# A change to a kernel

A Trainium2 kernel in Tile. Each change is traced through the code before it is run; then its result is given, and at the end why.

## The inputs

From the reference program:

~~~python
D_MODEL = 1024
BATCH = 1
SEQ = 1024
DEPTH = 1
CHUNK = 64
N_META = 16
ATTN_HEADS = 8
ATTN_HEAD_DIM = 64
ATTN_WIDTH = ATTN_HEADS * ATTN_HEAD_DIM
Q_BLOCK = 128
SSM_WIDTH = 512
SSM_GROUP = 16
SSM_GROUPS = SSM_WIDTH // SSM_GROUP
SSM_STATE = 64
D_FF = 2816
CONV_WIDTH = 3
RMS_EPS = 1e-6
SPLITS = (ATTN_WIDTH, 2 * ATTN_WIDTH, 3 * ATTN_WIDTH, 3 * ATTN_WIDTH + ATTN_HEADS,
          3 * ATTN_WIDTH + ATTN_HEADS + SSM_WIDTH)
IN_WIDTH = 3 * ATTN_WIDTH + ATTN_HEADS + SSM_WIDTH + 2 * D_MODEL
kernel_name = "hybrid_fox_s5_convffn_meta"
_drawn_inputs = setup_inputs
def setup_inputs(seed: int = 0) -> dict:
    key = jax.random.key(seed)
    ks = jax.random.split(key, 24)
    f32 = jnp.float32
    n = lambda k, shape, s: jax.random.normal(k, shape, f32) * s
    L = DEPTH
    log_dt = jax.random.uniform(ks[13], (L, SSM_GROUPS), f32, math.log(1e-3), math.log(1e-1))
    lam_im = jnp.broadcast_to(math.pi * jnp.arange(SSM_STATE, dtype=f32), (L, SSM_GROUPS, SSM_STATE))
    return {
        "x": jax.random.normal(ks[0], (BATCH, SEQ, D_MODEL), f32),
        "meta_tokens": n(ks[1], (N_META, D_MODEL), 1.0),
        "norm_mix_g": 1.0 + n(ks[2], (L, D_MODEL), 0.02),
        "w_in": n(ks[3], (L, D_MODEL, IN_WIDTH), D_MODEL ** -0.5),
        "b_forget": 2.0 + n(ks[4], (L, ATTN_HEADS), 0.5),
        "w_attn_out": n(ks[5], (L, ATTN_WIDTH, D_MODEL), ATTN_WIDTH ** -0.5),
        "ssm_lambda_re": -0.5 + n(ks[6], (L, SSM_GROUPS, SSM_STATE), 0.01),
        "ssm_lambda_im": lam_im + n(ks[7], (L, SSM_GROUPS, SSM_STATE), 0.01),
        "ssm_b_re": n(ks[8], (L, SSM_GROUPS, SSM_STATE, SSM_GROUP), (2 * SSM_GROUP) ** -0.5),
        "ssm_b_im": n(ks[9], (L, SSM_GROUPS, SSM_STATE, SSM_GROUP), (2 * SSM_GROUP) ** -0.5),
        "ssm_c_re": n(ks[10], (L, SSM_GROUPS, SSM_GROUP, SSM_STATE), SSM_STATE ** -0.5),
        "ssm_c_im": n(ks[11], (L, SSM_GROUPS, SSM_GROUP, SSM_STATE), SSM_STATE ** -0.5),
        "ssm_d": n(ks[12], (L, SSM_WIDTH), 1.0),
        "ssm_log_dt": log_dt,
        "w_glu": n(ks[14], (L, SSM_WIDTH, 2 * D_MODEL), SSM_WIDTH ** -0.5),
        "w_o": n(ks[15], (L, D_MODEL, D_MODEL), D_MODEL ** -0.5),
        "norm_ffn_g": 1.0 + n(ks[16], (L, D_MODEL), 0.02),
        "w_ffn_up": n(ks[17], (L, D_MODEL, 2 * D_FF), D_MODEL ** -0.5),
        "ffn_conv_w": n(ks[18], (L, CONV_WIDTH, 2 * D_FF), CONV_WIDTH ** -0.5),
        "ffn_conv_b": n(ks[19], (L, 2 * D_FF), 0.01),
        "w_ffn_down": n(ks[20], (L, D_FF, D_MODEL), D_FF ** -0.5),
        "norm_final_g": 1.0 + n(ks[21], (D_MODEL,), 0.02),
    }
def setup_inputs(seed=0):
    import zlib
    import numpy as np
    out = dict(_drawn_inputs(seed))
    spreads = {}
    factors = {'norm_mix_g': 6.29,
     'ssm_lambda_re': 8.0,
     'ssm_lambda_im': 2.953,
     'ssm_b_re': 4.144,
     'ssm_b_im': 4.179,
     'ssm_c_re': 4.199,
     'ssm_c_im': 4.172,
     'ssm_log_dt': 3.037,
     'norm_ffn_g': 4.012,
     'ffn_conv_b': 8.0,
     'norm_final_g': 2.747}
    for name, (base, spread) in spreads.items():
        noise = np.random.default_rng([zlib.crc32(name.encode()), seed]).standard_normal(out[name].shape)
        drawn = base * np.exp(spread * noise) if base else spread * noise
        out[name] = __import__('jax').numpy.asarray(drawn.astype(out[name].dtype))
    for name, factor in factors.items():
        out[name] = (out[name] * factor).astype(out[name].dtype)
    return out
~~~

## The kernel

This version passes the check below. Parts that the changes do not touch are left out, as marked.

~~~python
import math
from contextlib import ExitStack
import concourse.bass as bass
import concourse.tile as tile
from concourse import mybir
from concourse.masks import make_identity
from concourse._compat import with_exitstack
F = mybir.dt.float32
R = mybir.dt.float32r
I32 = mybir.dt.int32
BF = mybir.dt.bfloat16
AF = mybir.ActivationFunctionType
ALU = mybir.AluOpType
AX = mybir.AxisListType
PSUM = bass.MemoryType.PSUM
DRAM = bass.MemoryType.DRAM
P = 128
D = 1024
KD = D // P
META = 16
SEQ = 1024
L = META + SEQ
H = 8
DH = 64
AW = H * DH
SW = 512
G = 32
GC = 16
NS = 64
DFF = 2816
NFF = DFF // P
EPS = 1e-6
T0 = META - 2
LQ = L - T0
CH = 8
NCH = L // CH
GQ = G // 4
BLK = [(0, 272), (272, 384), (656, 384)]
QBLK = [(0, 342), (342, 342), (684, 342)]
TILES = [(0, META)] + [(META + P * i, P) for i in range(SEQ // P)]
@with_exitstack
def block_kernel(ctx, tc, x, meta, g1, w_q, w_k, w_v, w_f, w_u, w_g, b_f, w_ao, lam_d, bw_d, cw_d,
# ... lines 43 to 46 left out
    V, S, GP, PE, SY = nc.vector, nc.scalar, nc.gpsimd, nc.tensor, nc.sync
    def pool(stack, name, bufs=1, side=None, **k):
        return stack.enter_context(
            tc.tile_pool(name=name, bufs=bufs, side=side, reuse_waits="tile", **k))
# ... lines 51 to 56 left out
    def mm_ps():
        mm_n[0] += 1
        if mm_n[1] and mm_n[0] % 4 == 0:
            return po_ps()
        return pp.tile([P, 512], F, tag="mm", name="mm", bufs=3)
    def po_ps():
        return pp.tile([P, 512], F, tag="po", name="po", bufs=1)
    def s_ps(name="sp"):
        return pp.tile([P, 512], F, tag="sp", name=name, bufs=2)
    alt = [0]
    def st_ps():
        alt[0] ^= 1
        return s_ps() if alt[0] else t_ps()
    def t_ps(name="tp"):
        return pp.tile([P, 512], F, tag="tp", name=name, bufs=2)
    ident = cp.tile([P, P], F, name="ident")
    make_identity(nc, ident)
    nhalf = cp.tile([P, 1], F, name="nhalf")
    V.memset(nhalf, -0.5)
    one = cp.tile([P, 1], F, name="one")
    V.memset(one, 1.0)
    u_d = dp.tile([SW // P, P, P // GC, NCH], F, name="u_d")
    y_d = dp.tile([SW // P, P, P // GC, NCH], F, name="y_d")
    g_d = dp.tile([2 * D, LQ], F, name="g_d")
    m_d = dp.tile([D, LQ], F, name="m_d")
    f_d = dp.tile([H, L], F, name="f_d")
    l_d = dp.tile([H, L], F, name="l_d")
    o_d = dp.tile([AW, L], F, name="o_d")
    h_d = dp.tile([SEQ, D], F, name="h_d")
    a_d = dp.tile([DFF, SEQ], F, name="a_d")
    t_d = {p: dp.tile([DFF // 2, 512], F, name=f"t_d{p}") for p in (1, 2, 3, 5)}
    def stack(pl, t, n, s_=None):
        if s_ is None:
            s_ = pl.tile([P, KD, 64], R, tag="stk", name="stk")
        GP.memset(s_.bitcast(F), 0.0)
        for o, src in ((0, xhi), (32, xlo)):
            GP.tensor_copy(s_[:, :, o:o + n], src[:, :, t:t + n].bitcast(F))
        return s_
    def stacked(ps, s_, whi, wlo):
        for i in range(KD):
            PE.matmul(ps[:64], s_[:, i], whi[:, i], start=(i == 0), stop=False)
            PE.matmul(ps[:64], s_[:, i], wlo[:, i], start=False, stop=(i == KD - 1))
    def after(inst, first):
        tc.add_manual_dep(inst.ins, first.ins.name, mybir.DependencyInfo(
            mybir.DependencyClass.NoSync, mybir.DependencyReason.DATA), reason="order")
    def split_lo(eng, out_, src, hi):
        return eng.tensor_tensor(out_, src, hi.bitcast(F), ALU.subtract)
    def wchunk(src, k, eng=None, act=False, adds=False):
        raw = wp.tile([P, k, P], F, tag="raw", name="raw", padded_shape=[P, KD, P])
        ld = (GP if act else SY).dma_start(raw, src)
        if act:
            after(ld, pows[len(TILES) - 1])
        hi = wp.tile([P, k, P], R, tag="whi", name="whi", padded_shape=[P, KD, P])
        lo = wp.tile([P, k, P], R, tag="wlo", name="wlo", padded_shape=[P, KD, P])
        if act:
            S.copy(hi, raw)
        else:
            GP.tensor_scalar(hi, raw, 1.0, 0.0, ALU.mult, ALU.add)
        if adds:
            S.activation(lo, raw, AF.Copy, scale=-1.0)
            GP.dma_start(lo, src.bitcast(R), accum_op=ALU.add)
        else:
            split_lo(eng or V, lo, raw, hi)
        return hi, lo
    def dense_steps(ps, whi, wlo, ahi, alo, k):
        for i in range(k):
            yield PE.matmul(ps, whi[:, i, :], ahi[:, i], start=(i == 0), stop=False)
            yield PE.matmul(ps, whi[:, i, :], alo[:, i], start=False, stop=False)
            yield PE.matmul(ps, wlo[:, i, :], ahi[:, i], start=False, stop=(i == k - 1))
    def dense(*a):
        run(dense_steps(*a))
    def run(gen):
        for _ in gen:
            pass
    means, pows = [], []
    def norm_rows(pl, src, n, gB, xs, sq=None):
        if sq is None:
            sq = pl.tile([P, D], BF, tag="sq", name="sq")
        ss = pl.tile([P, 1], F, tag="ss", name="ss", bufs=3)
        sq_ = S.activation(sq[:n], src, AF.Square, accum_out=ss[:n])
        va = pl.tile([P, 1], F, tag="vr", name="vr", bufs=3)
        means.append(V.tensor_scalar(va[:n], ss[:n], 1.0 / D, EPS, ALU.mult, ALU.add))
        rs = pl.tile([P, 1], F, tag="rs", name="rs", bufs=3)
        pows.append(GP.tensor_tensor(rs[:n], va[:n], nhalf[:n], ALU.pow))
        scaled = V.scalar_tensor_tensor(out=xs[:n], in0=src, scalar=rs[:n], in1=gB[:n], op0=ALU.mult, op1=ALU.mult)
        return sq_, scaled
    turned, lows = [], []
    def to_feature(xs, n, dhi, dlo, col, bank=st_ps, also=None):
        cps = []
        for hf in range(2):
            tp = bank()
            t3 = tp.rearrange("p (k t) -> p k t", k=4)
            for k in range(4):
                turned.append(PE.transpose(t3[:, k, :n], xs[:n, (4 * hf + k) * P:(4 * hf + k + 1) * P], ident[:n, :n]))
            ho = dhi[:, 4 * hf:4 * hf + 4, col:col + n]
            cps.append(S.copy(ho, t3[:, :, :n]))
            lows.append(split_lo(V, dlo[:, 4 * hf:4 * hf + 4, col:col + n], t3[:, :, :n], ho))
            if also is not None:
                also(hf, t3, col, n)
        return cps
    def m_ps():
        return pp.tile([P, 512], F, tag="mm", name="mm", bufs=3)
    def parts(B, pieces, shift):
        return [(n, p0, shift + p0, [[t_[:, :, p0:p0 + n] for t_ in b] for b in B]) for p0, n in pieces]
    def seven(pl, A, kh, pieces, top, bot, one_by_one=False):
        A11, S3, S2, S1, A12, A22, S4 = A
        B11, T3, T2, T1, B21, T4, B22 = range(7)
        wide = max(p_[0] for p_ in pieces)
        st = []
        for n, l_, r_, B in pieces:
            if isinstance(pl, list):
                c1, u2, u3 = (t_[:, :n] for t_ in pl[len(st)])
            else:
                c1, u2, u3 = (pl.tile([P, wide], F, tag=tag, name=tag, bufs=2)[:, :n] for tag in ("c1", "u2", "u3"))
            st.append(dict(n=n, c1=c1, u2=u2, u3=u3, l=slice(l_, l_ + n), r=slice(r_, r_ + n), B=B))
        def prod(q, key, bank, a, b):
            joins = bank is None
            if not joins:
                q[key] = bank()[:, :q["n"]]
            ps, b = q[key], q["B"][b]
            for i in range(kh):
                bh, bl = (t_[:, i] for t_ in b)
                PE.matmul(ps, a[0][:, i], bh, start=(i == 0 and not joins), stop=False, skip_group_check=True)
                PE.matmul(ps, a[0][:, i], bl, start=False, stop=False, skip_group_check=True)
                PE.matmul(ps, a[1][:, i], bh, start=False, stop=(i == kh - 1), skip_group_check=True)
            return ps
        def add(to, a, b):
            V.tensor_tensor(to, a, b, ALU.add)
        steps = [lambda q: S.copy(q["c1"], prod(q, "a", m_ps, A11, B11)),
                 lambda q: add(q["u2"], prod(q, "b", s_ps, S2, T2), q["c1"]),
                 lambda q: S.copy(top[:, q["l"]], prod(q, "a", None, A12, B21)),
                 lambda q: add(q["u3"], prod(q, "b", None, S3, T3), q["c1"]),
                 lambda q: add(bot[:, q["r"]], prod(q, "c", t_ps, S1, T1), q["u3"]),
                 lambda q: add(bot[:, q["l"]], prod(q, "b", None, A22, T4), q["c1"]),
                 lambda q: add(top[:, q["r"]], prod(q, "c", None, S4, B22), q["u2"])]
        for step, q in ([(f_, q) for q in st for f_ in steps] if one_by_one else [(f_, q) for f_ in steps for q in st]):
            step(q)
    def weight_forms(a11, a12, a21, a22, combine, split_q):
        A11 = split_q(a11)
        s3 = combine(a11, a21, ALU.subtract)
        s2 = combine(a22, s3, ALU.subtract)
        S2, A12, S3 = split_q(s2), split_q(a12), split_q(s3)
        s4 = combine(a12, s2, ALU.subtract)
        s1 = combine(a21, a22, ALU.add)
        S1, A22, S4 = split_q(s1), split_q(a22), split_q(s4)
        return [A11, S3, S2, S1, A12, A22, S4]
    turn = [0]
    def rot():
        turn[0] += 1
        return (t_ps, s_ps, t_ps, s_ps, po_ps)[turn[0] % 5]()
    xp = pool(ctx, "feat", side="left")
    xhi = xp.tile([P, KD, L], R, name="xhi")
    xlo = xp.tile([P, KD, L], R, name="xlo")
    st_s = ExitStack()
    sp = pool(st_s, "ssm", side="left")
    st_n = ExitStack()
    n1 = pool(st_n, "norm1", side="left")
    g1B = sp.tile([P, D], F, tag="pc1", name="g1B")
    uc = {}
    uraw = [wp.tile([P, KD, P], F, tag="raw", name="uraw") for _ in range(2)]
    uraw += [sp.tile([P, KD, P], F, tag="Tm", name="uraw", bufs=2) for _ in range(2)]
    for tag, shape, n in (("U", [P, D], 2), ("ta", [P, GQ // 2, NCH], 1), ("tb", [P, GQ // 2, NCH], 1),
                          ("sm", [P, G], 1), ("usb", [P, CH, NCH], 2), *((t_, [P, CH, NCH], 1) for t_ in
                          ("pc0", "psn0", "pc1", "psn1")), ("sy", [P, D], 3), ("Gm", [P, D], 2)):
        sp.tile(shape, F, tag=tag, name=tag, bufs=n)
    def u_weights(m, behind=None):
        hi = wp.tile([P, KD, P], R, tag="whi", name="whi")
        lo = wp.tile([P, KD, P], R, tag="wlo", name="wlo")
        for j in range(2):
            sl = slice(4 * j, 4 * j + 4)
            high = S.copy(hi[:, sl], uraw[m][:, sl])
            low = split_lo(V, lo[:, sl], uraw[m][:, sl], hi[:, sl])
            if behind:
                after(high, behind[0])
                after(low, behind[1])
        uc[m] = hi, lo
    xm = sp.tile([META, D], F, tag="tq", name="xm", bufs=3)
    S.dma_start(xm, meta)
    g_row = sp.tile([1, D], F, tag="psn0", name="g_row", padded_shape=[1, CH * NCH])
    SY.dma_start(g_row, g1.unsqueeze(0))
    ones = n1.tile([1, P], F, name="ones")
    V.memset(ones, 1.0)
    for hf in range(2):
        half = slice(512 * hf, 512 * hf + 512)
        gp = st_ps()
        PE.matmul(gp, ones, g_row[:, half], start=True, stop=True)
        g_copy = V.tensor_copy(g1B[:, half], gp)
    ssm_log, ssm_loads, ssm_steps = ssm(tc, after, sp, st_ps, ident, u_d, y_d, lam_d, bw_d, cw_d, d_sk, l_dt)
    xts = [sp.tile([P, D], F, tag=tag, name="xt", bufs=n) for tag, n in (("sy", 3), ("Gm", 2), ("Wi", 2), ("U", 2))
           for _ in range(2 + (tag == "sy"))][:8]
    for i in range(8):
        SY.dma_start(xts[i], x[P * i:P * i + P])
        if i in (1, 2, 4, 6):
            m = (1, 2, 4, 6).index(i)
            SY.dma_start(uraw[m], w_u[m])
    ssm_loads()
    def keep_busy(n):
        idle = m_ps()
        for _ in range(n):
            tr = PE.transpose(idle[:, :P], ident, ident)
            if turned:
                for t_ in turned:
                    after(tr, t_)
    keep_busy(10)
    done, scales = [], []
    sq1 = sp.tile([P, D], BF, tag="psn1", name="sq")
    for i, (t, n) in enumerate(TILES):
        if i == 3:
            u_weights(0, (done[1][-1], lows[5]))
            u_weights(1, (done[2][-1], lows[5]))
        elif i == 6:
            next(ssm_steps)
            for op in ssm_log:
                after(op, scales[4])
        xt = xts[i - 1] if i else xm
        sq_, scaled = norm_rows(n1, xt[:n], n, g1B, xt, sq1)
        scales.append(scaled)
        if i == 1:
            after(scales[0], scaled)
        if i == 2:
            after(means[2], scales[0])
        if i >= 3:
            for cp_ in done[max(i - 2, 2)]:
                after(sq_, cp_)
        done.append(to_feature(xt, n, xhi, xlo, t, rot))
        if i == 1:
            for tr in turned[:8]:
                after(tr, turned[-1])
            keep_busy(4)
    st_n.close()
    ssm_tables, ssm_chain = next(ssm_steps)
    def u_proj(m0):
        us = {}
        for m in (m0, m0 + 1):
            if m not in uc:
                u_weights(m)
            us[m] = sp.tile([P, CH, NCH], F, tag="usb", name="usb", bufs=2)
        order = [(b, m) for b in BLK for m in (m0, m0 + 1)]
        for (t, n), m in order if m0 == 0 else sorted(order, key=lambda o: o[1]):
            ps = mm_ps()
            (whi, wlo), ah, al = uc[m], xhi[:, :, t:t + n], xlo[:, :, t:t + n]
            terms = [(whi, ah), (wlo, ah), (whi, al)] if t else [(whi, ah), (whi, al), (wlo, ah)]
            for q, (w_, a_) in enumerate(terms):
                for i in range(KD):
                    mm = PE.matmul(ps[:, :n], w_[:, i], a_[:, i], start=(q + i == 0), stop=(q == 2 and i == KD - 1))
            if m0 + t == 0:
                for tr in turned[24 + 8 * m:32 + 8 * m]:
                    after(tr, mm)
            S.copy(us[m][:, :, t // CH:(t + n) // CH], ps[:, :n].rearrange("p (n j) -> p j n", j=CH))
        for m in (m0, m0 + 1):
            um = u_d[m].rearrange("(j c) g n -> g c j n", c=GC)
            for g in range(P // GC):
                SY.dma_start(um[g], us[m][GC * g:GC * g + GC])
    chains = {}
    def begin(q):
        ssm_tables(q)
        chains[q] = ssm_chain(q)
        next(chains[q])
    u_proj(0)
    begin(0)
    begin(1)
    u_proj(2)
    for q in range(4):
        run(chains[q])
        if q < 2:
            begin(q + 2)
    st_g = ExitStack()
    gp_ = pool(st_g, "gates", side="right")
    okeep = {}
    def gate_chunk(i, pl, tanh):
        whi, wlo = wchunk(w_g[i], KD, GP, act=not tanh, adds=not tanh)
        if tanh:
            gs = pl.tile([P, LQ], F, tag="gs", name="gs", bufs=1)
        for t, n in QBLK:
            ps = mm_ps()
            yield from dense_steps(ps[:, :n], whi, wlo, xhi[:, :, T0 + t:T0 + t + n],
                                   xlo[:, :, T0 + t:T0 + t + n], KD)
            if tanh:
                S.activation(gs[:, t:t + n], ps[:, :n], AF.Tanh, scale=0.5)
            else:
                gs = pl.tile([P, LQ // 3], F, tag="gs", name="gs", bufs=2)
                S.activation(gs, ps[:, :n], AF.Sigmoid)
                S.dma_start(g_d[P * i:P * i + P, t:t + n], gs)
        if tanh:
            GP.tensor_scalar(gs, gs, 0.5, 0.5, ALU.mult, ALU.add)
            if pl is not gp_ and i == KD - 1:
                okeep["g"] = gs
            else:
                SY.dma_start(g_d[P * i:P * i + P], gs)
    for i in range(KD, 2 * KD):
        run(gate_chunk(i, gp_, False))
    st_g.close()
    st_s.close()
    st_f = ExitStack()
    fp = pool(st_f, "fgate", side="right")
    fraw = fp.tile([P, KD, H], F, name="fraw")
    wf = fp.tile([P, KD, 64], R, name="wf")
    bf = fp.tile([H, 1], F, name="bf")
    def forget_w():
        SY.dma_start(fraw, w_f)
        SY.dma_start(bf, b_f.unsqueeze(1))
        GP.memset(wf.bitcast(F), 0.0)
        S.copy(wf[:, :, :H], fraw)
        split_lo(V, wf[:, :, 32:32 + H], fraw, wf[:, :, :H])
    st_k = ExitStack()
    qps = [pool(st_k, "qkA", side="left")]
    def qk_tiles(pr):
        return {n: qps[pr % 2].tile([P, L], R, tag=n, name=n) for n in ("q0", "q1", "k0", "k1", "kl")}
    def project_qk(pr, t_):
        for w in range(2):
            whi, wlo = wchunk((w_q, w_k)[w][pr], KD, GP if pr else V, act=pr == 0)
            for t, n in BLK:
                ps = mm_ps()
                yield from dense_steps(ps[:, :n], whi, wlo, xhi[:, :, t:t + n], xlo[:, :, t:t + n], KD)
                s_ = slice(t, t + n)
                p0, p1 = ps[:64, :n], ps[64:, :n]
                if w == 0:
                    S.copy(t_["q0"][:64, s_], p0)
                    S.copy(t_["q1"][64:, s_], p1)
                    split_lo(V, t_["q0"][64:, s_], p0, t_["q0"][:64, s_])
                    split_lo(V, t_["q1"][:64, s_], p1, t_["q1"][64:, s_])
                else:
                    S.copy(t_["k0"][:64, s_], p0)
                    S.copy(t_["k1"][64:, s_], p1)
                    S.copy(t_["k0"][64:, s_], p0)
                    S.copy(t_["k1"][:64, s_], p1)
                    split_lo(V, t_["kl"][:64, s_], p0, t_["k0"][:64, s_])
                    split_lo(V, t_["kl"][64:, s_], p1, t_["k1"][64:, s_])
    st_z, st_k2 = ExitStack(), ExitStack()
    gz = pool(st_k2, "gated", side="left")
    zp = pool(st_z, "glu", side="left")
    TH = L // 2
    NC2 = NCH // 2
    T3, T2, T1 = ([zp.tile([P, 2, TH], R, name=f"z{i}{w}") for w in "hl"] for i in (3, 2, 1))
    zhi = zp.tile([P, 4, L], R, name="zhi")
    zlo = zp.tile([P, 4, L], R, name="zlo")
    def zblock(r, h_):
        return [t_[:, 2 * r:2 * r + 2, TH * h_:TH * h_ + TH] for t_ in (zhi, zlo)]
    def forget():
        fl_ = gz.tile([P, L], F, tag="gl", name="fl_", bufs=2)[:H]
        fx = gz.tile([P, L], F, tag="gl", name="fx", bufs=2)[:H]
        for t, n in BLK:
            ps = mm_ps()
            for i in range(KD):
                PE.matmul(ps[:64, :n], wf[:, i, :], xhi[:, i, t:t + n], start=(i == 0), stop=False)
                PE.matmul(ps[:64, :n], wf[:, i, :], xlo[:, i, t:t + n], start=False, stop=(i == KD - 1))
            S.copy(fx[:, t:t + n], ps[32:32 + H, :n])
            V.scalar_tensor_tensor(out=fl_[:, t:t + n], in0=ps[:H, :n], scalar=bf, in1=fx[:, t:t + n],
                                   op0=ALU.add, op1=ALU.add)
        SY.dma_start(l_d, fl_)
    def forget_sums():
        fl_ = gz.tile([P, L], F, tag="ms", name="fl_", bufs=2)[:H]
        fx = gz.tile([P, L], F, tag="ms", name="fx", bufs=2)[:H]
        SY.dma_start(fl_, l_d)
        V.scalar_tensor_tensor(out=fx, in0=fl_, scalar=-1.0, in1=fl_, op0=ALU.mult, op1=ALU.max)
        S.activation(fx, fx, AF.Exp, scale=-1.0)
        S.activation(fx, fx, AF.Ln, bias=one[:H])
        V.scalar_tensor_tensor(out=fx, in0=fl_, scalar=0.0, in1=fx, op0=ALU.min, op1=ALU.subtract)
        V.tensor_tensor_scan(fl_, one[:H].broadcast_to([H, L]), fx, 0.0, ALU.mult, ALU.add)
        GP.tensor_scalar(fx, fl_, -8.0, 0.0, ALU.mult, ALU.add)
        SY.dma_start(f_d, fx)
        if "f_d" in dbg:
            SY.dma_start(dbg["f_d"], fx)
    def fold(t_):
        return t_.rearrange("p (n j) -> p j n", j=CH)
    def load_z():
        zts = []
        for m in range(4):
            tag = "gl" if m % 2 else "ms"
            zt = gz.tile([P, CH, NCH], F, tag=tag, name="zt", bufs=2)
            ym = y_d[m].rearrange("(j c) g n -> g c j n", c=GC)
            for g in range(GQ):
                (GP if m == 3 and g % 2 else SY).dma_start(zt[GC * g:GC * g + GC], ym[g])
            zts.append(zt)
        for m in range(4):
            w_ = NC2 if m < 2 else NCH
            zh, zl = (fold(t_[:, m, :CH * w_]) for t_ in (zhi, zlo))
            S.copy(zh, zts[m][:, :, :w_])
            split_lo(V, zl, zts[m][:, :, :w_], zh)
        def part(r, h_, k):
            return zts[2 * r + k][:, :, NC2 * h_:NC2 * h_ + NC2]
        T4 = zblock(0, 1)
        for k in range(2):
            fa, fb = (gz.tile([P, L], F, tag="cg", name="zf", bufs=2) for _ in range(2))
            f1, f2, f3, f4 = (fold(f_[:, TH * q:TH * q + TH]) for f_ in (fa, fb) for q in range(2))
            V.tensor_tensor(f1, part(0, 1, k), part(0, 0, k), ALU.subtract)
            V.tensor_tensor(f3, part(1, 1, k), part(0, 1, k), ALU.subtract)
            V.tensor_tensor(f2, part(1, 1, k), f1, ALU.subtract)
            V.tensor_tensor(f4, part(1, 0, k), f2, ALU.subtract)
            for f_, t_ in zip((fa, fa, fb, fb), (T1, T2, T3, T4)):
                q = 0 if t_ is T1 or t_ is T3 else TH
                hi, lo = t_[0][:, k], t_[1][:, k]
                S.copy(hi, f_[:, q:q + TH])
                split_lo(V, lo, f_[:, q:q + TH], hi)
        return T4
    def glu(i):
        gs = gz.tile([P, LQ], F, tag="gl", name="gl", bufs=2, padded_shape=[P, L])
        SY.dma_start(gs, g_d[D + P * i:D + P * i + P])
        raw = wp.tile([P, KD, P], F, tag="raw", name="raw")
        for q in range(2):
            SY.dma_start(raw[:, 4 * q:4 * q + 4], w_glu[KD * q + i])
        def split_q(src):
            t_ = slots[n_used[0] % len(slots)]
            n_used[0] += 1
            S.copy(t_[:, 0], src)
            split_lo(GP if i and n_used[0] % 7 in (5, 6) else V, t_[:, 1], src, t_[:, 0])
            return t_[:, 0], t_[:, 1]
        def combine(a, b, op):
            f_ = zp.tile([P, 2, P], F, tag="sf", name="sf", bufs=2)
            (GP if i else V).tensor_tensor(f_, a, b, op)
            return f_
        A = weight_forms(raw[:, 0:2], raw[:, 2:4], raw[:, 4:6], raw[:, 6:8], combine, split_q)
        ms = gz.tile([P, L], F, tag="ms", name="ms", bufs=2)
        cg = gz.tile([P, L], F, tag="cg", name="cg", bufs=2)
        seven(zp, A, 2, parts([zblock(0, 0), T3, T2, T1, zblock(1, 0), T4, zblock(1, 1)],
                              [(0, TH // 2), (TH // 2, TH // 2)], TH), ms, cg)
        return i, gs, ms[:, T0:], cg[:, T0:]
    def gate(i, gs, ms, cg, behind=None):
        for q in range(3):
            sl = slice(342 * q, 342 * q + 342)
            sg = S.activation(cg[:, sl], cg[:, sl], AF.Sigmoid)
            if behind is not None:
                after(sg, behind)
            GP.tensor_tensor(cg[:, sl], cg[:, sl], gs[:, sl], ALU.mult)
            V.tensor_tensor(ms[:, sl], ms[:, sl], cg[:, sl], ALU.mult)
        SY.dma_start(m_d[P * i:P * i + P], ms)
# ... lines 483 to 489 left out
    slots = []
    for q in range(4):
        t_ = wp.tile([P, 2, 2, 2, P], R, tag="wlo" if q % 2 else "whi", name="ops")
        slots += [t_[:, 0], t_[:, 1]]
    t_ = zp.tile([P, 2, 2, 2, P], R, name="ops")
# ... lines 495 to 501 left out
    vt = vp.tile([P, len(TILES), H, P], R, name="vt")
# ... lines 503 to 505 left out
    wvh = wvp.tile([P, KD, AW], R, name="wvh")
    wvl = wvp.tile([P, KD, AW], R, name="wvl")
    def value_weights(q):
        if q < 2:
            raw = wp.tile([P, 2, AW], F, tag="raw", name="raw")
        else:
            raw = gz.tile([P, L], F, tag="gl" if q == 2 else "cg", name="raw", bufs=2)
            raw = raw[:, :2 * AW].rearrange("p (k m) -> p k m", k=2)
        SY.dma_start(raw, w_v[:, 2 * q:2 * q + 2])
        sl = slice(2 * q, 2 * q + 2)
        cp_ = S.copy(wvh[:, sl], raw)
        split_lo(V, wvl[:, sl], raw, wvh[:, sl])
        return cp_
    def values():
        def lead(ps, t, n):
            for i in range(KD):
                PE.matmul(ps[:n], xhi[:, i, t:t + n], wvh[:, i], start=(i == 0), stop=False)
                PE.matmul(ps[:n], xlo[:, i, t:t + n], wvh[:, i], start=False, stop=False)
            return ps
        ahead = {c: lead(mm_ps(), *TILES[c]) for c in (1, 2)}
        for c, (t, n) in [*enumerate(TILES)][1:] + [(0, TILES[0])]:
            ps = ahead.get(c) or mm_ps()
            o = ps[:n]
            if c == 0:
                stacked(ps, vstk, wvh, wvl)
                mv = wvp.tile([META, AW], F, name="mv")
# ... lines 532 to 534 left out
            else:
                if c not in ahead:
                    lead(ps, t, n)
                for i in range(KD):
                    PE.matmul(o, xhi[:, i, t:t + n], wvl[:, i], start=False, stop=(i == KD - 1))
            p3 = o.rearrange("p (h d) -> p h d", d=DH)
            S.copy(vt[:n, c, :, :DH], p3)
# ... lines 542 to 554 left out
    KS = [META + P * c for c in range(len(TILES))]
    qzero = [[ap.tile([P, P], R, name=f"qz{e}{j}") for j in range(2)] for e in range(2)]
# ... lines 557 to 559 left out
    def scores(t_, e, c, fb):
# ... lines 561 to 565 left out
        dg = kc - n
        qz = qzero[e][c % 2]
        GP.tensor_copy(qz[hr, :m_], Qs[hr, t:t + m_].bitcast(F))
        fm = ap.tile([P, P], F, tag="fm", name="fm", bufs=2)
        GP.affine_select(out=fm[:n, :n], in_=fb[:n, dg:kc], pattern=[[-1, n]],
                         compare_op=ALU.is_ge, fill=-1e30, base=0, channel_multiplier=1)
        pt = ap.tile([P, L], F, tag="pt", name="pt", bufs=4)
        mx = ap.tile([P, 4], F, tag="mx", name="mx", bufs=4)
# ... lines 574 to 588 left out
        nm = ap.tile([P, 4], F, tag="nm", name="nm", bufs=4)
# ... lines 590 to 596 left out
    def pv(h, cs, pts, ob):
# ... lines 598 to 602 left out
        def order(grp):
            return grp[::-1] if grp[-1] > cs[0] else grp
        def keys(grp):
            return P if cs[0] else TILES[grp[0]][1]
        def turn(grp):
# ... lines 608 to 619 left out
            th = ap.tile([P, 512], R, tag="th", name="th", bufs=2)
            tl = ap.tile([P, 512], R, tag="tl", name="tl", bufs=2)
# ... lines 622 to 640 left out
        ot = ap.tile([64, 256], F, tag="ot", name="ot", bufs=1)
        S.copy(ot[:, :w], po[64:, :w])
        V.tensor_tensor(ob[64 * e:64 * e + 64, :w], po[:64, :w], ot[:, :w], ALU.add)
    GA = [2, 1, 1, 3]
    SLACK = 5
    QKN = 2 * len(BLK) * 3 * KD
    GAN = len(QBLK) * 3 * KD
    HOOKS = 2 * sum(1 + (c + 1) // 2 for c in range(1, len(TILES), 2))
# ... lines 649 to 651 left out
    def fill():
        k = -(-left[0] // max(1, left[1]))
        left[1] -= 1
        anchor = marks[-SLACK] if len(marks) >= SLACK else None
        for _ in range(k):
            if left[0] > 0:
                left[0] -= 1
                mm = next(stream, None)
                if mm is not None and anchor is not None:
                    tc.add_manual_dep(mm.ins, anchor.ins.name, mybir.DependencyInfo(
                        mybir.DependencyClass.NoSync, mybir.DependencyReason.DATA), reason="spread")
                    anchor = None
    def chain_(*gens):
        for g_ in gens:
            yield from g_
    units = [((0,), e) for e in range(2)] + [((c, c + 1), e) for c in range(1, len(TILES), 2) for e in range(2)]
    mm_n[1] = False
    done = 0
    for pr in range(H // 2):
        fbs = []
        for e in range(2):
            fb = ap.tile([P, L], F, tag="fb", name="fb", bufs=2)
# ... lines 674 to 677 left out
        if not last_pair:
            qk_next = qk_tiles(pr + 1)
            gens.append(project_qk(pr + 1, qk_next))
            cnt += QKN
        for i in range(done, done + GA[pr]):
            gens.append(gate_chunk(i, ap, True))
            cnt += GAN
        done += GA[pr]
        stream = chain_(*gens)
        left[:] = [cnt, HOOKS]
# ... lines 688 to 692 left out
        def second(cs, e, pts):
            if e == 0:
                obs[cs] = ap.tile([P, 256], F, tag="ob", name="ob", bufs=1)
            pv(2 * pr + e, cs, pts, obs[cs])
            if e == 1:
                t, w = TILES[cs[0]][0], sum(TILES[c][1] for c in cs)
                if last_pair:
                    oh, ol = okeep[pr]
                    S.copy(oh[:, t:t + w], obs[cs][:, :w])
                    split_lo(V, ol[:, t:t + w], obs[cs][:, :w], oh[:, t:t + w])
                else:
                    SY.dma_start(o_d[P * pr:P * pr + P, t:t + w], obs[cs][:, :w])
# ... lines 705 to 729 left out
    def wo_half(pl, hf, rp, rtag):
        hi = pl.tile([P, KD, 512], R, name=f"woh{hf}")
        lo = pl.tile([P, KD, 512], R, name=f"wol{hf}")
        for m in range(4):
            raw = rp.tile([P, KD, P], F, tag=rtag, name="raw", bufs=1 if rtag == "wraw" else 2)
            SY.dma_start(raw, w_o[4 * hf + m])
            sl = slice(P * m, P * m + P)
            S.copy(hi[:, :, sl], raw)
            split_lo(V, lo[:, :, sl], raw, hi[:, :, sl])
        return hi, lo
    st_m = ExitStack()
    mg = pool(st_m, "mergein", side="left")
    for m in (1, 2):
        of = mg.tile([P, LQ], F, tag="mi", name="of", bufs=2)
        S.dma_start(of, o_d[P * m:P * m + P, T0:])
        okeep[m] = mg.tile([P, LQ], R, name=f"ohi{m}"), mg.tile([P, LQ], R, name=f"olo{m}")
        S.copy(okeep[m][0], of)
        split_lo(V, okeep[m][1], of, okeep[m][0])
    def side_loads(i):
        ga = None
        if i < KD - 1:
            ga = mg.tile([P, LQ], F, tag="ga", name="ga", bufs=2)
            SY.dma_start(ga, g_d[P * i:P * i + P])
        mi = mg.tile([P, LQ], F, tag="mi", name="mi", bufs=2)
        SY.dma_start(mi, m_d[P * i:P * i + P])
        return ga, mi
    side = side_loads(0)
    for mm in gate_chunk(KD - 1, mg, True):
        tc.add_manual_dep(mm.ins, marks[-1].ins.name, mybir.DependencyInfo(
            mybir.DependencyClass.NoSync, mybir.DependencyReason.DATA), reason="reserve")
    os_ = [(m, *(o[:, -LQ:] for o in okeep[m])) for m in (0, 3, 1, 2)]
    for i in range(KD):
# ... lines 762 to 771 left out
        V.tensor_tensor(mi, mi, ga, ALU.add)
        S.copy(xhi[:, i, T0:], mi)
        split_lo(GP, xlo[:, i, T0:], mi, xhi[:, i, T0:])
        if i == 1:
            wo = [wo_half(wop, 0, mg, "wraw")]
    st_m.close()
    st_k.close()
    if "mhi" in dbg:
        SY.dma_start(dbg["mhi"], xhi[:, :, T0:].bitcast(F)); SY.dma_start(dbg["mlo"], xlo[:, :, T0:].bitcast(F))
    QP = 256
    KH = KD // 2
    st_t = ExitStack()
    tl = pool(st_t, "tleft", side="left")
    SLOT = KH * (QP + 2)
    def slot(tag, n, name, dt=F):
        return tl.tile([P, n], dt, tag=tag, name=name, padded_shape=[P, SLOT])
# ... lines 788 to 795 left out
    g2B = n2.tile([P, D], F, name="g2B")
# ... lines 797 to 800 left out
    def wo_tile(hf, c, t, n):
# ... lines 802 to 805 left out
        if c == 0:
            stacked(ps, hstk, woh, wol)
            ml = n2.tile([2, 512], F, tag="xs", name="ml", bufs=2, padded_shape=[2, D])
            S.copy(ml, ps[32:32 + n])
            V.tensor_tensor(dst[:, sl], ml, dst[:, sl], ALU.add)
        else:
            for i in range(KD):
                PE.matmul(ps, xhi[:, i, t:t + n], woh[:, i], start=(i == 0), stop=False)
                PE.matmul(ps, xhi[:, i, t:t + n], wol[:, i], start=False, stop=False)
                PE.matmul(ps, xlo[:, i, t:t + n], woh[:, i], start=False, stop=(i == KD - 1))
        V.tensor_tensor(dst[:, sl], ps[:n], dst[:, sl], ALU.add)
        return dst
# ... lines 818 to 824 left out
    cwt = fc.tile([P, 4, 2 * NFF], F, name="cwt")
    SY.dma_start(cwt, cwt_d)
    def cwc(j, m):
        return cwt[:, j, m:m + 1]
    rp = pool(st_r, "upw", side="right")
    for q in range(3):
        rp.tile([P, KD, P], F, tag="raw", name="raw", bufs=3)
    for q in range(8):
        rp.tile([P, 2, KH, P], R, tag="sw", name="sw", bufs=8)
    st_f = ExitStack()
    fp = pool(st_f, "upf", side="right")
    for q in range(2):
        fp.tile([P, KH, P], F, tag="sf", name="sf", bufs=2)
    t1 = pool(st_f, "tright", side="right")
    PW = [QP, QP + 2]
    PL = [(0, QP), (2 * QP, 3 * QP)]
    HOME = {(0, 1): "a1", (0, 2): "a2", (0, 3): "hm", (0, 4): "stk", (1, 3): "h0", (1, 4): "h1", (1, 1): "h2", (1, 2): "h3"}
    raws = {}
    def place(tag, p, name, dt):
        pl = t1 if tag in ("a1", "a2") else tl
        t_ = pl.tile([P, KH * PW[p]], dt, tag=tag, name=name, padded_shape=[P, SLOT])
        return t_.rearrange("p (k n) -> p k n", k=KH)
    def form(p, q):
        if (p, q) not in raws:
            raws[p, q] = place(HOME[p, q], p, f"t{q}f", F)
        return raws[p, q]
    def keep(hf, t3, col, n):
        a = col - T0
        for p in range(2):
            for h_ in range(2):
                q0 = PL[p][h_]
                lo_, hi_ = max(a, q0), min(a + n, q0 + PW[p])
                if lo_ < hi_:
                    S.copy(form(p, (1 if h_ else 3) + hf)[:, :, lo_ - q0:hi_ - q0], t3[:, :, lo_ - a:hi_ - a])
    copied = []
    for c, (t, n) in N2:
        dst = wo_tile(1, c, t, n)
        xs = n2.tile([P, D], F, tag="xs", name="xs", bufs=2)
        norm_rows(n2, dst, n, g2B, xs, xs)
        copied.append(to_feature(xs, n, xhi, xlo, t, also=keep)[1])
        if c:
            SY.dma_start(h_d[P * (c - 1):P * c], dst)
    st_2.close()
    st_1.close()
    if "h2" in dbg:
        SY.dma_start(dbg["h2"], h_d); SY.dma_start(dbg["xn2"], xhi[:, :, T0:].bitcast(F))
    tq = pool(st_t, "tforms", side="left")
    ha = pool(st_f, "hid", side="right")
    for q in range(3):
        ha.tile([P, LQ], F, tag="h", name="hg", bufs=3, padded_shape=[P, LQ + 2])
    def up_raw(m):
        raw = rp.tile([P, KD, P], F, tag="raw", name="raw", bufs=3)
        SY.dma_start(raw, w_up[m])
        return raw
    def ring():
        t_ = rp.tile([P, 2, KH, P], R, tag="sw", name="sw", bufs=8)
        return t_[:, 0], t_[:, 1]
    def split_q(src):
        hi, lo = ring()
        S.copy(hi, src)
        split_lo(V, lo, src, hi)
        return hi, lo
    sums = []
    def combine(a, b, op):
        f_ = fp.tile([P, KH, P], F, tag="sf", name="sf", bufs=2)
        sums.append(GP.tensor_tensor(f_, a, b, op))
        return f_
    def w_block(k, h_, j):
        c0 = P * (2 * j + k)
        return w_dn[c0:c0 + P, 512 * h_:512 * h_ + 512]
    def down_weight_sums(i, first):
        def own(p, j):
            return t_d[p][P * j:P * j + P]
        for back, p, src, more in ((0, 3, lambda j: w_block(0, 0, j), False), (0, 1, lambda j: w_block(0, 1, j), False),
                                   (1, 3, lambda j: w_block(0, 1, j), True), (1, 1, lambda j: w_block(1, 1, j), True),
                                   (2, 2, lambda j: own(3, j), False), (3, 2, lambda j: w_block(1, 1, j), True),
                                   (4, 5, lambda j: own(2, j), False), (5, 5, lambda j: w_block(1, 0, j), True)):
            j = i - back
            if 0 <= j < NFF // 2:
                d_ = GP.dma_start(own(p, j), src(j), accum_op=ALU.add) if more else SY.dma_start(own(p, j), src(j))
                after(d_, first)
    def glue(g_, v_, c):
        S.activation(g_, g_, AF.Silu)
        (V if c == NFF - 1 else GP).tensor_tensor(v_, v_, g_, ALU.mult)
        (GP if c >= NFF - 2 else SY).dma_start(a_d[P * c:P * c + P], v_)
    convs = []
    def conv_out(m, tag):
        return slot("h4" if tag == "og" else "h5", SEQ, tag)
    def plain_pair(c):
        res = []
        last = c == NFF - 1
        banks = iter((m_ps, m_ps, m_ps, s_ps, t_ps, s_ps) if last else (m_ps, m_ps, m_ps, po_ps, m_ps, m_ps))
        for m, tag in ((NFF + c, "og"), (c, "ov")):
            raw = up_raw(m)
            w2 = [split_q(raw[:, KH * q:KH * q + KH]) for q in range(2)]
            if last:
                o = down1.tile([P, SEQ], F, tag=tag, name=tag, padded_shape=[P, LQ + 2])
            else:
                o = conv_out(m, tag)
            for t, n in QBLK:
# ... lines 925 to 927 left out
                for i in range(KD):
                    whi, wlo = w2[i // KH]
                    PE.matmul(ps[:, :w + 2], whi[:, i % KH], xhi[:, i, sl], start=(i == 0), stop=False)
                    PE.matmul(ps[:, :w + 2], whi[:, i % KH], xlo[:, i, sl], start=False, stop=False)
                    PE.matmul(ps[:, :w + 2], wlo[:, i % KH], xhi[:, i, sl], start=False, stop=(i == KD - 1))
                o_ = o[:, t:t + w]
                first = S.activation(o_, ps[:, :w], AF.Identity, bias=cwc(3, m), scale=cwc(0, m))
# ... lines 935 to 941 left out
    LOW = {2: ("hm", "stk"), 3: ("a1", "a2"), 1: ("h6", "h7"), 4: ("h3", "h2")}
    def token_forms(p):
        b, d, a, c = (form(p, q) for q in (1, 2, 3, 4))
        T3, T1, T2, T4 = d, b, a, c
        def op(o, u, v, how):
            for k in range(0, KH, 2):
                V.tensor_tensor(*(t_[:, k:k + 2] for t_ in (o, u, v)), how)
# ... lines 949 to 951 left out
        op(T4, c, T2, ALU.subtract)
        done = {}
        for i, t_ in ((2, T2), (3, T3), (1, T1), (4, T4)):
            if p == 0:
                hi, lo = (tq.tile([P, KH, QP], R, name=f"t{i}{w}") for w in "hl")
# ... lines 957 to 961 left out
            else:
                neg = S.activation(lo, t_, AF.Copy, scale=-1.0)
                if not p:
                    after(neg, copied[7 if i == 2 else 8])
                GP.dma_start(lo, t_.bitcast(R), accum_op=ALU.add)
                cp_ = S.copy(hi, t_)
                if not p:
                    after(cp_, copied[7 if i == 2 else 8])
            done[i] = [hi, lo]
        def x_(r, h_):
            c0 = T0 + PL[p][h_]
            return [t_[:, KH * r:KH * r + KH, c0:c0 + PW[p]] for t_ in (xhi, xlo)]
        return PW[p], *PL[p], [x_(0, 0), done[3], done[2], done[1], x_(1, 0), done[4], x_(1, 1)]
    def block_pair(c):
        rg, rv = up_raw(NFF + c), up_raw(c)
        n_ = len(sums)
        A = weight_forms(rg[:, :KH], rg[:, KH:], rv[:, :KH], rv[:, KH:], combine, split_q)
        down_weight_sums(c - 2, sums[n_])
        hg = ha.tile([P, LQ], F, tag="h", name="hg", bufs=3, padded_shape=[P, LQ + 2])
        hv = ha.tile([P, LQ], F, tag="h", name="hv", bufs=3, padded_shape=[P, LQ + 2])
# ... lines 982 to 1003 left out
    def op_tiles(a, b):
        return [down1.tile([P, 4, 512], R, name=f"op{q}") for q in range(a, b)]
    def a_room(kh):
        for q in range(3):
            down1.tile([P, 512], F, tag=f"a{kh}{q}", name="ar")
# ... lines 1009 to 1011 left out
    for tag in ("og", "ov"):
        down1.tile([P, D], F, tag=tag, name=tag, padded_shape=[P, LQ + 2])
    for q in range(8):
        down1.tile([P, 512], F, tag="w", name="wr", bufs=8)
# ... lines 1016 to 1019 left out
    def flat(t_):
        return t_.rearrange("p k n -> p (k n)")
    ops = [[t_[:, w] for w in range(4)] for t_ in small]
    ops += [[flat(t_)[:, 2048 * q + 512 * w:2048 * q + 512 * w + 512] for w in range(4)]
            for t_ in (xhi, xlo) for q in range(4)]
    pairs, halves = {}, {}
    def raw_tile(j, k, h_):
        if (k, h_) not in pairs.setdefault(j, {}):
            if j % 4 < 3:
                t_ = down1.tile([P, 512], F, tag=f"a{k}{h_}{j % 4}", name="ar")
            else:
                if k == 0:
                    halves[j, h_] = (dn.tile([P, D], F, tag="a3", name="a3") if h_ else
                                     down1.tile([P, D], F, tag="og", name="a3", padded_shape=[P, LQ + 2]))
# ... lines 1034 to 1040 left out
    USES = {0: ((0, 0),), 4: ((1, 0),), 1: ((0, 0), (0, 1)), 2: ((1, 1), (0, 0)), 5: ((1, 1),), 3: ((1, 1), (0, 1)),
            6: ((0, 0), (1, 0))}
    def forms(g, p):
# ... lines 1044 to 1049 left out
        for j in groups[g]:
            wr.append(down1.tile([P, 512], F, tag="w", name="wr", bufs=8))
# ... lines 1052 to 1054 left out
        for q_, j in enumerate(groups[g]):
# ... lines 1056 to 1067 left out
            for q, src in ((0, a_), (2, wr[q_])):
                hi = S.copy(slot[q], src)
                cut = split_lo(eng, slot[q + 1], src, slot[q])
                if (g, p) == (0, 5):
                    after(cut, sums[-1])
                if early:
                    i = 2 * len(groups[0]) * ORDER.index(p) + 2 * q_ + q // 2
                    after(hi, convs[1 + i // 3][0])
                    after(cut, convs[1 + i // 3][1])
                if eng is V:
                    mine.append(cut)
# ... lines 1079 to 1081 left out
    JOINS = {4: 0, 5: 1, 6: 3}
    MINUS = (1, 2, 3, 6)
    SETS = ((m_ps, m_ps, m_ps, po_ps), (s_ps, t_ps, s_ps, t_ps))
    held = {}
    def banks(g, p):
        if p in JOINS:
            return held[JOINS[p]]
        held[p] = [b() for b in SETS[(g + (p == 1)) % 2]]
        if (g, p) == items[-2]:
            spare.append(s_ps())
        return held[p]
    spare = []
    HALF = [slice(0, 512), slice(512, D)]
    ss = {}
    def square(c, cols):
        s_ = dn.tile([P, 1], F, tag="ss", name="ss", bufs=4)
        S.activation(sq[:, :cols.stop - cols.start], hs[c][:, cols], AF.Square, accum_out=s_)
        va = dn.tile([P, 1], F, tag="va", name="va", bufs=12)
        ss[c], more = va, ss.get(c, eps)
        return S.activation(va, s_, AF.Identity, bias=more, scale=1.0 / D)
    def finish(c, a, b):
        rs = dn.tile([P, 1], F, tag="rs", name="rs", bufs=2)
        GP.tensor_tensor(rs, ss[c], nhalf, ALU.pow)
        right = V.scalar_tensor_tensor(out=hs[c][:, b], in0=hs[c][:, b], scalar=rs, in1=gfB[:, b], op0=ALU.mult, op1=ALU.mult)
        SY.dma_start(out[P * c:P * c + P, b], hs[c][:, b])
        left = S.activation(hs[c][:, a], hs[c][:, a], AF.Copy, scale=rs)
        S.dma_start(out[P * c:P * c + P, a], hs[c][:, a])
        scaled.append((right, left))
    scaled = []
    def product(g, p, slots, first, last, cuts):
        l_, r_ = HALF
        joins = p in JOINS
        for t, bk in enumerate(banks(g, p)):
# ... lines 1115 to 1119 left out
            for b_, c0, n in parts:
# ... lines 1121 to 1129 left out
                else:
                    if drains:
                        for cut in cuts[len(cuts) * t // 4:len(cuts) * (t + 1) // 4]:
                            after(cut, drains[-1])
                    drains.append(V.tensor_tensor(to, to, ps, ALU.subtract if p in MINUS else ALU.add))
                if last and p == 6:
# ... lines 1136 to 1140 left out
            if p in (3, 6) and scaled:
                after(scaled[-1][0], drains[-1])
                after(scaled[-1][1], squared)
            if p == 2:
                for d_, op in ((bot[:, l_], ALU.add), (bot[:, r_], ALU.subtract), (top[:, r_], ALU.subtract)):
# ... lines 1146 to 1156 left out
    ORDER = (0, 4, 1, 2, 5, 3, 6)
# ... lines 1158 to 1161 left out
    def prepare():
        new = []
        while len(ready) < len(items) and room[0] >= len(groups[items[len(ready)][0]]):
            g, p = items[len(ready)]
            room[0] -= len(groups[g])
            ready[g, p], mine = forms(g, p)
            new += mine
        return new
# ... lines 1170 to 1173 left out
    sq = dn.tile([P, 512], BF, name="sq")
    eps = dn.tile([P, 1], F, name="eps")
    V.memset(eps, EPS)
    for tag, b_ in (("ss", 4), ("va", 12), ("rs", 2)):
        for q in range(b_):
            dn.tile([P, 1], F, tag=tag, name=tag, bufs=b_)
    gfB = down1.tile([P, D], F, tag="ov", name="gfB", padded_shape=[P, LQ + 2])
    dn.tile([P, D], F, tag="a3", name="a3")
    hs = {c: dn.tile([P, D], F, name=f"hs{c}") for c in range(KD)}
    u2 = [dn.tile([P, 512], F, name=f"u2{c}") for c in range(4)]
# ... lines 1184 to 1192 left out
def ssm(tc, after, sp, s_ps, ident, u_d, y_d, lam_d, bw_d, cw_d, d_sk, l_dt):
    nc = tc.nc
    V, S, GP, PE, SY = nc.vector, nc.scalar, nc.gpsimd, nc.tensor, nc.sync
    n_small = [0]
    log = []
    def TS(*a):
        log.append(V.tensor_scalar(*a))
    def TT(*a):
        log.append(V.tensor_tensor(*a))
    bufs = dict(Gm=2, Tm=2, Wi=2, U=2, tq=3, sy=3, wr=2, wi=2, dt8=1, ta=1, tb=1, pc0=1, psn0=1, pc1=1, psn1=1, dg=1)
    def big(tag, shape, name=None):
        return sp.tile(shape, F, tag=tag, name=name or tag, bufs=bufs[tag])
    def sm(shape, name=None, dt=F):
        n_small[0] += 1
        nm = name or f"sm{n_small[0]}"
        return sp.tile(shape, dt, name=nm, tag=nm)
# ... lines 1209 to 1215 left out
    def loads():
        SY.dma_start(cAB, cw_d)
        SY.dma_start(bw, bw_d)
        SY.dma_start(dT, d_sk)
    def rest():
# ... lines 1221 to 1227 left out
        W = [P, G]
        def rnd(o, a):
            TS(o, a, 12582912.0, 12582912.0, ALU.add, ALU.subtract)
        def STT(o, a, c, b, op0, op1):
            log.append(V.scalar_tensor_tensor(out=o, in0=a, scalar=c, in1=b, op0=op0, op1=op1))
        def horner(o, z, cs):
            TS(o, z, cs[0], None, ALU.mult)
            for c in cs[1:]:
                STT(o, o, c, z, ALU.add, ALU.mult)
        def expf(o, a):
            n, r, t, e = tmp
            TS(n, a, 1.4426950408889634, None, ALU.mult)
            TS(n, n, -126.0, 127.0, ALU.max, ALU.min)
            rnd(n, n)
            STT(r, n, -0.693359375, a, ALU.mult, ALU.add)
            STT(r, n, 2.12194440e-4, r, ALU.mult, ALU.add)
            horner(t, r, [1 / 5040, 1 / 720, 1 / 120, 1 / 24, 1 / 6, 0.5, 1.0])
            TS(e, n, 127.0, 8388608.0, ALU.add, ALU.mult)
            STT(o, t, 1.0, e.bitcast(F), ALU.add, ALU.mult)
        def absf(o, a):
            V.scalar_tensor_tensor(out=o, in0=a, scalar=-1.0, in1=a, op0=ALU.mult, op1=ALU.max)
        def cmul(o, a, br, bi, t, u):
            TT(t, a, br, ALU.mult)
            TT(u, a, bi, ALU.mult)
            TT(o[:, 0], t[:, 0], u[:, 1], ALU.subtract)
            TT(o[:, 1], t[:, 1], u[:, 0], ALU.add)
# ... lines 1254 to 1286 left out
        E = big("wr", [P, 2, CH, G], "E")
        w1, w2 = (big(n, [P, 2, 4, G], n) for n in ("ta", "tb"))
        def both(t_, n):
            return t_.unsqueeze(1).broadcast_to([P, 2, n, G])
# ... lines 1291 to 1323 left out
        NP_ = G // 2
        NLG = NCH.bit_length()
# ... lines 1326 to 1337 left out
        NH = NP_ // 2
        def rotation(h):
# ... lines 1340 to 1356 left out
            return pc, psn
        rot = [rotation(0)]
        yield
        cA, cB = cAB[:, 0], cAB[:, 1]
# ... lines 1361 to 1368 left out
        SH = [P, G, GC]
        def bc(t_):
            return t_.unsqueeze(2).broadcast_to(SH)
# ... lines 1372 to 1377 left out
        HQ = GQ // 2
        state = {}
        Tms = [big("Tm", [P, GQ, P]) for _ in range(2)]
        for Tm in Tms:
# ... lines 1382 to 1386 left out
            def bcx(t_, n):
                return t_[:, g0:g0 + GQ].unsqueeze(2).broadcast_to([P, GQ, n, GC])
            def bcp(t_, n):
                return t_[:, :n, g0:g0 + GQ].rearrange("p t g -> p g t").unsqueeze(3).broadcast_to([P, GQ, n, GC])
# ... lines 1391 to 1423 left out
        def chain(qt):
            g0 = qt * GQ
            Gm, Tm, Wi, dt8 = state.pop(qt)
            U = big("U", [P, GQ, NCH])
# ... lines 1428 to 1438 left out
            yield
            rc, rs = (t_[:, qt % 2 * HQ:qt % 2 * HQ + HQ] for t_ in rot[qt // 2])
            ta, tb = (big(n, [P, HQ, NCH]) for n in ("ta", "tb"))
            TT(ta, wr, rc, ALU.mult)
# ... lines 1443 to 1447 left out
            def fl(t_):
                return t_.rearrange("p a n -> p (a n)")
# ... lines 1450 to 1461 left out
            if qt == 0:
                n_ = len(log)
                rot.append(rotation(1))
                after(log[n_], log[n_ - 1])
            Y = big("sy", [P, GQ, NCH], "Y")
            for q in range(0, GQ, 3):
# ... lines 1468 to 1479 left out
_OUTS = [((1, SEQ, D), "float32")]
# ... lines 1481 to 1484 left out
    def by_rows(w):
        return w.reshape(-1, P, w.shape[1]).transpose(1, 0, 2)
    def blocks(w):
        return w.reshape(w.shape[0] // P, P, -1, P).transpose(2, 1, 0, 3)
    def twice(re, im):
        return _np.stack([_np.concatenate([re, im]), _np.concatenate([im, re])], axis=1)
# ... lines 1491 to 1502 left out
def kernel(**inputs):
# ... lines 1504 to 1510 left out
    for name, a in _laid_out(**inputs).items():
        a = _np.ascontiguousarray(a)
        arrays[f"in_{name}_dram"] = a
        args.append(nc.dram_tensor(f"in_{name}_dram", a.shape, _mybir.dt.from_np(a.dtype), kind="ExternalInput").ap())
    for i, (shape, dtype) in enumerate(_OUTS):
        dt = _mybir.dt.from_np(_np.dtype(dtype))
        args.append(nc.dram_tensor(f"out_{i}_dram", shape, dt, kind="ExternalOutput").ap())
# ... lines 1518 to 1522 left out
~~~

## The check

Each version is built for the chip and then run in the instruction-level simulator with its race detector on. The run must end, and the outputs must be finite and agree with the reference within bounds. A version can fail by a data race, a semaphore race, a deadlock, NaN or inf, wrong values, a read of memory that it has not written, or a refusal by the build. The simulator fills memory that was never written with NaN and refuses most reads of bytes that still belong to an earlier tile. Tile gives a tile its slot at its first write; tiles of one tag take their slots in the order in which the code first writes them, while other ready work may be reordered; a deadlock over slots is found when the kernel is built.

## Change 1, to the kernel above

~~~diff
--- before.py
+++ after.py
@@ -281,7 +281,8 @@
         done.append(to_feature(xt, n, xhi, xlo, t, rot))
         if i == 1:
             for tr in turned[:8]:
-                after(tr, turned[-1])
+                after(tr, turned[11])
+                after(tr, turned[15])
             keep_busy(4)
     st_n.close()
     ssm_tables, ssm_chain = next(ssm_steps)
~~~

### Trace

1. The diff has one hunk, in the `TILES` loop at `i == 1`. For each `tr` in `turned[:8]`, `after(tr, turned[-1])` becomes `after(tr, turned[11])` plus `after(tr, turned[15])`. It adds no buffer, tag, shape or semaphore of its own. It adds only ordering edges among TensorE transposes, whose outputs are PSUM tiles of tags "sp", "tp" and "po".

2. Which transposes do the indices name? `turned` starts empty, and only `to_feature` appends to it, once per k in 4 and per hf in 2, so 8 per tile. `keep_busy` issues transposes without appending. After i=0 (meta, n=16) the list holds 0..7. After i=1 (n=128) it holds 0..15. At the hunk `turned[-1]` is therefore `turned[15]`, so the second new edge is exactly the old one. The only new edge is from `turned[11]`, which is hf=0, k=3 of tile 1. Both indices exist, so no index error arises.

3. Which way does the edge point? `after(inst, first)` calls `tc.add_manual_dep(inst.ins, first.ins.name, ...)`. Other uses fix the sense: `after(ld, pows[len(TILES) - 1])` holds a later load behind an earlier pow, and `after(sq_, cp_)` holds a square behind copies already traced. So `inst` waits for `first`. Each of `turned[0..7]` waits for `turned[11]` and `turned[15]`, both traced later. A forward edge of this kind is already present in the old line and in `after(scales[0], scaled)`.

4. Which PSUM tiles do these write? `to_feature(xt, n, xhi, xlo, t, rot)` calls `bank()` once per hf. `rot` increments `turn[0]` first, then indexes `(t_ps, s_ps, t_ps, s_ps, po_ps)`. By call:
 - meta hf0: turn 1, index 1, `s_ps`, written by `turned[0..3]`;
 - meta hf1: turn 2, index 2, `t_ps`, written by `turned[4..7]`;
 - tile 1 hf0: turn 3, index 3, `s_ps`, written by `turned[8..11]`;
 - tile 1 hf1: turn 4, index 4, `po_ps`, written by `turned[12..15]`.
 No earlier use of `rot` is printed; it is defined just before this phase.

5. Does the old edge alone close a loop? `turned[15]` belongs to the "po" tile. That tile has no predecessor in its tag among the meta transposes. Its group can run before the meta transposes. Then `turned[0..3]` first-write the meta "sp" tile, and `turned[8..11]` may follow with tile 1's "sp" tile. The schedule po group, meta, tile 1 hf0 satisfies everything, so the old edge has an order.

6. Does the new edge still leave an order? Tiles of one tag are first written in code order. Tag "sp" has the meta hf0 tile before the tile 1 hf0 tile. The first write of the former is one of `turned[0..3]`, all of which are now held by `turned[11]`. But `turned[11]` writes the later "sp" tile, so neither it nor any of `turned[8..10]` can make that tile's first write until one of `turned[0..3]` has written. Hence `turned[0]` waits for `turned[11]`, which waits on the tag order for `turned[0]`. `turned[1]`, `turned[2]` and `turned[3]` are held behind `turned[11]` too.

7. Do the two slots of "sp" break the loop? `bufs=2` could let both tiles live together, once earlier `s_ps` users such as `gp` are evacuated. The number of free slots does not change the order of first writes, so a second slot gives `turned[11]` no right to pass the meta tile. Any `st_ps` use by `ssm` lies in its left-out lines and would not remove the order between these two tiles.

8. Can another write claim the meta "sp" tile first? Its name is the local `tp` of that `to_feature` call. It is written only by the four transposes; `S.copy` and `split_lo` read it. No other first writer exists.

9. Remaining places: data dependencies, `keep_busy(4)` (behind every transpose in `turned`) and the later `u_proj` edges on `turned[24 + 8 * m:...]` are unaltered. No operand or memory placement changes, so no numeric or legality fault competes.

10. The loop of step 6 holds on every schedule and comes before any execution, since slot allocation happens at build time. The forecast is a deadlock over the "sp" tag between the meta and tile 1 transposes, found while the kernel is built.

Verdict before the run: it deadlocks (chance of passing: 5 in 100).

### Result

The version deadlocked.

~~~text
DeadlockException: Deadlock detected!
Tile psn_1162 (needed by I-1165, InstMemset from kernel.py::1345) is waiting for a slot of tag 'psn1' of pool 'ssm' (bufs=1); all of that tag's slots are held by sq_169.
Tile pc_1161 (needed by I-1164, InstMemset from kernel.py::1344) is waiting for a slot of tag 'pc1' of pool 'ssm' (bufs=1); all of that tag's slots are held by g1B_99.
Tile Tm_629 (needed by I-631, InstMemset from kernel.py::1383) is waiting for a slot of tag 'Tm' (without tag= or offset=, a tile's tag is its name) of pool 'ssm' (bufs=2); all of that tag's slots are held by uraw_102, uraw_103.
Tile dg_899 (needed by I-900, InstTensorTensor from kernel.py::1202) is waiting for a slot of tag 'dg' (without tag= or offset=, a tile's tag is its name) of pool 'ssm' (bufs=1); all of that tag's slots are held by dg_825.
If the tiles on a line above must be live at the same time, raise bufs= for their tag or give some of them another tag.
  line 1519, in kernel: with _tile.TileContext(nc, schedule_with_timeline_sim=True) as tc:
~~~

## Trying a fix

Step 6 found it: turned[0] and turned[11] wait on each other through tag "sp", and turned[1..3] are held behind turned[11]. The message names only stalled followers: sq_169 keeps 'psn1', g1B_99 'pc1', uraw_102 and uraw_103 'Tm', dg_825 'dg'. The turned[11] edge can stay on turned[4:8], which write tag "tp".

~~~diff
--- before.py
+++ after.py
@@ -282,6 +282,7 @@
         if i == 1:
             for tr in turned[:8]:
+                after(tr, turned[15])
+            for tr in turned[4:8]:
                 after(tr, turned[11])
-                after(tr, turned[15])
             keep_busy(4)
     st_n.close()
~~~

The order po group, turned[0..3], turned[8..11], turned[4..7] now meets every edge and the first-write order of tag "sp". Its two slots hold both tiles once gp is copied out, and tile 1 takes no "tp" tile, so the kept edge closes no loop there. The remaining risk is a left-out ssm use of st_ps that sits in "sp" or "tp", or a second loop that this one hid. Both look small, since no operand changes. Chance of passing: 92 in 100.

The patched version passed the check.

The run confirms that dropping the `turned[11]` edge from `turned[0..3]` frees the build; the patched version was not run on a chip. The patch cures the fault and gives up part of the change: the meta hf0 transposes now wait only for `turned[15]`. That the 'Tm' and 'dg' holds follow from the same stall rests partly on left-out `ssm` lines, though both went with it. No other printed place needs mending.

## Why change 1 failed

The deciding rule is in the stated check: tiles of one tag are first written in the order in which the code writes them. An edge from the later tile's writer to every writer of the earlier one contradicts it, whatever the number of slots. Before the change the single edge named `turned[15]`, in the "po" tile, which has no meta tile ahead of it in its tag.

On a chip. The build stops while the instructions are being ordered, so no program exists and nothing reaches a chip.

The trace in hindsight. Step 6 decided it: the new edge from `turned[11]` against first-write order in tag "sp". Recounting `rot` gives indices 1, 2, 3 and 4 for the first four calls, as step 4 lists, and `turned[-1]` is `turned[15]` at the hunk, as step 2 says. Step 5's free order for the old edge agrees with the first kernel passing.

Step 7 touched left-out `ssm` lines but did not rest on them. The failing run settles that the build stops. It does not name the "sp" pair; that pair follows from the printed `rot` and the stated first-write order. The patched version bears it out: it keeps `turned[15]` on all eight meta transposes and `turned[11]` on `turned[4:8]`, and it passes. The trace did not follow the stall to the tags that the message prints, and it named no second fault.

To carry over. When manual edges make earlier instructions wait for a later one, work out which tile and tag each writes, here under the rotating bank picker `rot`; if they write different tiles of one tag and every instruction that could first write the earlier tile is held, directly or through other waits, behind a write of the later tile, the edges run against first-write order.
